# A change to a kernel

A Trainium2 kernel in Tile. Each change is traced through the code before it is run; then its result is given, and at the end why.

## The inputs

From the reference program:

~~~python
D_MODEL = 1024
BATCH = 1
SEQ = 1024
DEPTH = 2
N_HEADS = 16
N_KV_HEADS = 2
HEAD_DIM = 64
GROUP = N_HEADS // N_KV_HEADS
ROT_DIM = HEAD_DIM // 4
ROPE_THETA = 500000.0
WINDOW = 128
BLOCK = 128
CONV_CH = D_MODEL // 2
CONV_WIDTH = 31
D_FF = -(-(8 * D_MODEL) // (3 * 256)) * 256
EPS = 1e-6
Q_W = N_HEADS * HEAD_DIM
KV_W = N_KV_HEADS * HEAD_DIM
IN_W = Q_W + 2 * KV_W + 2 * CONV_CH + 2 * D_MODEL
SPLITS = tuple(int(s) for s in np.cumsum([Q_W, KV_W, KV_W, CONV_CH, CONV_CH, D_MODEL])[:])
kernel_name = "hybrid_swa_sink_conformer_gated"
_drawn_inputs = setup_inputs
def setup_inputs(seed: int = 0) -> dict:
    key = jax.random.key(seed)
    ks = jax.random.split(key, 16)
    f32 = jnp.float32
    def nrm(k, shape, scale):
        return jax.random.normal(k, shape, f32) * scale
    return {
        "x": nrm(ks[0], (BATCH, SEQ, D_MODEL), 1.0),
        "norm_mix": 1.0 + nrm(ks[1], (DEPTH, D_MODEL), 0.02),
        "w_in": nrm(ks[2], (DEPTH, D_MODEL, IN_W), D_MODEL ** -0.5),
        "q_norm": 1.0 + nrm(ks[3], (DEPTH, HEAD_DIM), 0.02),
        "k_norm": 1.0 + nrm(ks[4], (DEPTH, HEAD_DIM), 0.02),
        "sinks": nrm(ks[5], (DEPTH, N_HEADS), 0.5),
        "conv_w": nrm(ks[6], (DEPTH, CONV_WIDTH, CONV_CH), CONV_WIDTH ** -0.5),
        "conv_b": nrm(ks[7], (DEPTH, CONV_CH), 0.02),
        "conv_ln_g": 1.0 + nrm(ks[8], (DEPTH, CONV_CH), 0.02),
        "conv_ln_b": nrm(ks[9], (DEPTH, CONV_CH), 0.02),
        "w_conv_out": nrm(ks[10], (DEPTH, CONV_CH, D_MODEL), CONV_CH ** -0.5),
        "w_out": nrm(ks[11], (DEPTH, D_MODEL, D_MODEL), D_MODEL ** -0.5),
        "norm_ffn": 1.0 + nrm(ks[12], (DEPTH, D_MODEL), 0.02),
        "w_gate_up": nrm(ks[13], (DEPTH, D_MODEL, 2 * D_FF), D_MODEL ** -0.5),
        "w_down": nrm(ks[14], (DEPTH, D_FF, D_MODEL), D_FF ** -0.5),
    }
def setup_inputs(seed=0):
    import zlib
    import numpy as np
    out = dict(_drawn_inputs(seed))
    spreads = {}
    factors = {'norm_mix': 4.544,
     'q_norm': 8.0,
     'k_norm': 8.0,
     'sinks': 28.707,
     'conv_b': 3.132,
     'conv_ln_g': 5.149,
     'conv_ln_b': 5.727,
     'norm_ffn': 2.893}
    for name, (base, spread) in spreads.items():
        noise = np.random.default_rng([zlib.crc32(name.encode()), seed]).standard_normal(out[name].shape)
        drawn = base * np.exp(spread * noise) if base else spread * noise
        out[name] = __import__('jax').numpy.asarray(drawn.astype(out[name].dtype))
    for name, factor in factors.items():
        out[name] = (out[name] * factor).astype(out[name].dtype)
    return out
~~~

## The kernel

This version passes the check below.

~~~python
import heapq
import itertools
from contextlib import ExitStack
import numpy as np
import concourse.bass as bass
import concourse.tile as tile
from concourse import mybir
from concourse.masks import make_identity
from concourse._compat import with_exitstack
F32 = mybir.dt.float32
F32R = mybir.dt.float32r
U32 = mybir.dt.uint32
AF = mybir.ActivationFunctionType
ALU = mybir.AluOpType
AX = mybir.AxisListType
PSUM = bass.MemoryType.PSUM
DRAM = bass.MemoryType.DRAM
P = 128
T = 1024
D = 1024
DEPTH = 2
KD = D // P
NB = T // P
HD = 64
NH = 16
CC = 4
CW = 31
DFF = 2816
NF = DFF // P
EPS = 1e-6
NEG = -1.0e30
HALF = 512
V_GM = 0
V_GF = 8
V_GQ = 16
V_GK = 17
V_CB = 18
V_LG = 22
V_LB = 26
V_CWT = 30
V_SK = V_CWT + CC * CW
NV = V_SK + NH
W_Q, W_K, W_V, W_U, W_UG, W_GA, W_GB = 0, 8, 9, 10, 14, 18, 26
@with_exitstack
def trunk(ctx, tc, xT, win, wcv, wout, wgu, wdn, vecs, cosT, sinT, outT):
    nc = tc.nc
    def pool(name, bufs=1, space=None, stack=None):
        kw = dict(name=name, bufs=bufs, reuse_waits="tile")
        if space is not None:
            kw["space"] = space
        if space is DRAM:
            kw.pop("reuse_waits")
        return (stack or ctx).enter_context(tc.tile_pool(**kw))
    cst = pool("cst")
    hlp = pool("hl")
    wp = pool("w")
    tp = pool("t")
    sm = pool("sm", 2)
    dp = pool("dp", 1, DRAM)
    psm = pool("psm", 1, PSUM)
    order = ctx.enter_context(tc.manual_schedule(engines=MAN))
    ident = cst.tile([P, P], F32, name="ident")
    make_identity(nc, ident)
    onesD = cst.tile([P, 1], F32, name="onesD")
    nc.gpsimd.memset(onesD, 1.0 / D)
    onesC = cst.tile([P, 1], F32, name="onesC")
    nc.gpsimd.memset(onesC, 1.0 / HALF)
    onesmat = cst.tile([P, P], F32, name="onesmat")
    nc.gpsimd.memset(onesmat, 1.0)
    meanmat = cst.tile([P, P], F32, name="meanmat")
    nc.gpsimd.memset(meanmat, 1.0 / HALF)
    blk1 = cst.tile([P, 2], F32, name="blk1")
    nc.gpsimd.memset(blk1, 0.0)
    nc.gpsimd.memset(blk1[0:HD, 0:1], 1.0)
    nc.gpsimd.memset(blk1[HD:P, 1:2], 1.0)
    mprev = cst.tile([P, P], F32, name="mprev")
    nc.gpsimd.memset(mprev, 1.0)
    nc.gpsimd.affine_select(out=mprev, in_=mprev, pattern=[[1, P]], compare_op=ALU.is_gt,
                            fill=0.0, base=0, channel_multiplier=-1)
    mneg = cst.tile([P, P], F32, name="mneg")
    nc.gpsimd.memset(mneg, 0.0)
    nc.gpsimd.affine_select(out=mneg, in_=mneg, pattern=[[-1, P]], compare_op=ALU.is_ge,
                            fill=NEG, base=0, channel_multiplier=1)
    mhalf = cst.tile([P, 16], F32, name="mhalf")
    nc.gpsimd.memset(mhalf, -0.5)
    vec = []
    for l in range(DEPTH):
        v = cst.tile([P, NV], F32, name=f"vec{l}")
        if l == 0:
            nc.scalar.dma_start(v, vecs[l])
        vec.append(v)
    ct = cst.tile([P, T], F32, name="ct")
    st_ = cst.tile([P, T], F32, name="st_")
    wseq = []
    wends = []
    for l in range(DEPTH):
        for j in INPROJ:
            wseq.append((win[l, j], KD * P))
        for i in range(8):
            wseq.append((wcv[l, i], CC * P))
        for e in range(KD):
            wseq.append((wout[l, e], KD * P))
        for group in FGROUPS:
            for f in group:
                wseq.append((wgu[l, f], KD * P))
                wseq.append((wgu[l, NF + f], KD * P))
            prev = FGROUPS[FGROUPS.index(group) - 1] if group[0] else ()
            for f in prev:
                wseq.append((wdn[l, f], D))
        for f in FGROUPS[-1]:
            wseq.append((wdn[l, f], D))
        wends.append(len(wseq))
    raws, ready, given = [], [], [0, 0, 0]
    extra = []
    def fetch(limit=len(wseq)):
        while given[2] < limit and given[2] <= given[0] + (AHEAD2 if extra else AHEAD) + 1:
            src, n = wseq[given[2]]
            raw = wp.tile([P, n], F32, tag="raw", bufs=WRAW, name="raw")
            nc.sync.dma_start(raw, src)
            raws.append(raw)
            given[2] += 1
        while given[1] < given[2] and given[1] <= given[0] + (AHEAD2 if extra else AHEAD):
            n = wseq[given[1]][1]
            raw = raws.pop(0)
            more = extra and given[1] < extra[1] and given[1] % 2
            if more:
                wh = extra[0].tile([P, n], F32R, tag="wh2", bufs=2, name="wh2")
                wl = extra[0].tile([P, n], F32R, tag="wl2", bufs=2, name="wl2")
            else:
                wh = wp.tile([P, n], F32R, tag="wh", bufs=WHI, name="wh")
                wl = wp.tile([P, n], F32R, tag="wl", bufs=WLO, name="wl")
            nc.scalar.copy(wh, raw)
            nc.gpsimd.tensor_tensor(out=wl, in0=raw, in1=wh.bitcast(F32), op=ALU.subtract)
            ready.append((wh, wl))
            given[1] += 1
    def next_w():
        fetch()
        given[0] += 1
        return ready.pop(0)
    clock = [0]
    events = []
    serial = itertools.count()
    def at(when, fn):
        heapq.heappush(events, (when, next(serial), fn))
    def after(n, fn):
        at(clock[0] + n, fn)
    busy = set()
    turn = [0]
    def when_free(bank, n, fn):
        def go():
            if bank in busy:
                after(0.25, go)
            else:
                fn()
        after(n, go)
    def tick():
        clock[0] += 1
        while events and events[0][0] <= clock[0]:
            heapq.heappop(events)[2]()
    def flush():
        while events:
            heapq.heappop(events)[2]()
    def mm3(ps, w, wc, x, first, last):
        wh, wl = w
        xh, xl = x
        for j, (a, b) in enumerate(((wh, xh), (wh, xl), (wl, xh))):
            for n in range(2):
                sl = slice(n * HALF, (n + 1) * HALF)
                nc.tensor.matmul(ps[:, sl], a[:, wc], b[:, sl],
                                 start=first and j == 0, stop=last and j == 2)
    def pstile(wide=False):
        turn[0] = (turn[0] + 1) % 3 if wide else 0
        if wide and turn[0] == 2:
            return psm.tile([P, 4, 2 * P], F32, tag="S", bufs=1, name="ps").rearrange("p a b -> p (a b)")
        return psm.tile([P, T], F32, tag="ps", bufs=2, name="ps")
    def ps_pT(name):
        return psm.tile([P, HALF], F32, tag="pT", bufs=1, name=name)
    def ps_o(name):
        return psm.tile([P, HALF], F32, tag="po", bufs=1, name=name)
    def dense(xs, wide=False):
        w = next_w()
        ps = pstile(wide)
        n = len(xs)
        for k in range(n):
            mm3(ps, w, slice(k * P, (k + 1) * P), xs[k], k == 0, k == n - 1)
            if k < n - 1:
                tick()
        return ps
    def t4(name):
        return tp.tile([P, T], F32, tag="t4", bufs=T4, name=name)
    def pair(tag_i):
        h = hlp.tile([P, T], F32R, tag="hl", bufs=16, name=f"h{tag_i}")
        l_ = hlp.tile([P, T], F32R, tag="hl", bufs=16, name=f"l{tag_i}")
        return h, l_
    def split_plain(x, i):
        h, l_ = pair(i)
        nc.scalar.copy(h, x)
        nc.vector.tensor_tensor(out=l_, in0=x, in1=h.bitcast(F32), op=ALU.subtract)
        return h, l_
    def split_g(x, g, i):
        h, l_ = pair(i)
        nc.scalar.activation(h, x, AF.Copy, scale=g)
        nc.vector.scalar_tensor_tensor(out=l_, in0=x, scalar=g, in1=h.bitcast(F32),
                                       op0=ALU.mult, op1=ALU.subtract)
        return h, l_
    def sumsq(acc, x, e, first=False, add=None):
        sq = acc if e == 0 else t4("sq")
        if first:
            nc.gpsimd.tensor_tensor(out=sq, in0=x, in1=x, op=ALU.mult)
        else:
            nc.scalar.activation(sq, x, AF.Square)
        if e > 0:
            (add or nc.gpsimd).tensor_tensor(out=acc, in0=acc, in1=sq, op=ALU.add)
    def tokmean(pss, acc, ones):
        for b in range(NB):
            nc.tensor.matmul(pss[:, b:b + 1], acc[:, b * P:(b + 1) * P], ones, start=True, stop=True)
        return pss[:, 0:NB]
    def rsqrt_eps(pss, out):
        tmp = sm.tile([P, NB], F32, tag="rse", name="rse")
        nc.vector.tensor_scalar(out=tmp, in0=pss, scalar1=1.0, scalar2=EPS, op0=ALU.mult, op1=ALU.add)
        nc.gpsimd.tensor_tensor(out=out, in0=tmp, in1=mhalf[:, 0:NB], op=ALU.pow)
        return tmp
    def diag(r):
        dg = t4("dg")
        nc.vector.tensor_tensor(out=dg.rearrange("p (b c) -> p b c", b=NB),
                                in0=ident.unsqueeze(1).broadcast_to([P, NB, P]),
                                in1=r.unsqueeze(2).broadcast_to([P, NB, P]), op=ALU.mult)
        return dg
    def bcast_half(pb, dg, out, n):
        sl = slice(n * HALF, (n + 1) * HALF)
        nc.tensor.matmul(pb, onesmat, dg[:, sl], start=True, stop=True)
        nc.scalar.copy(out[:, sl], pb)
    xsp = None
    for l in range(DEPTH):
        vl = vec[l]
        def V(c, n=1):
            return vl[:, c:c + n]
        acc = t4("acc")
        xs = []
        if l == 0:
            ins = ExitStack()
            ip = pool("ip", 1, None, ins)
            xin = [ip.tile([P, T], F32, name=f"xi{e}") for e in range(KD)]
            with tc.manual_schedule(engines={mybir.EngineType.SP}):
                fetch(1)
                for e in range(KD):
                    nc.sync.dma_start(xin[e], xT[e])
                    if e == 0:
                        fetch(2)
                nc.sync.dma_start(vec[1], vecs[1])
                nc.sync.dma_start(ct, cosT)
                nc.sync.dma_start(st_, sinT)
        for e in range(KD):
            x = xin[e] if l == 0 else xacc[e]
            if l > 0:
                nc.sync.dma_start(xsp[e], x)
            xs.append(split_g(x, V(V_GM + e), f"x{e}"))
            sumsq(acc, x, e, l == 0, nc.vector if l == 0 else None)
        if l == 0:
            ins.close()
        if l > 0:
            extra.clear()
            ffn.close()
        mix = ExitStack()
        mp = pool("mp", 1, None, mix)
        e64 = mp.tile([P, NB], F32, name="e64")
        R = mp.tile([P, T], F32, name="R")
        lsum = mp.tile([P, T], F32, name="lsum")
        yd = [dp.tile([P, T], F32, name=f"yd{l}_{c}") for c in range(CC)]
        zd = [dp.tile([P, T], F32, name=f"zd{l}_{c}") for c in range(CC)]
        mA = [dp.tile([P, T], F32, name=f"mA{l}_{i}") for i in range(8)]
        sB = [dp.tile([P, T], F32, name=f"sB{l}_{i}") for i in range(8)]
        att = ExitStack()
        ap_ = pool("ap", 1, None, att)
        rot = ap_.tile([P, T], F32, name="rot")
        nc.gpsimd.memset(rot, 0.0)
        def norm_a():
            rtok = sm.tile([P, NB], F32, tag="rtok", name="rtok")
            msx = rsqrt_eps(tokmean(ps_o("pss"), acc, onesD), rtok)
            nc.vector.tensor_scalar(out=e64, in0=msx, scalar1=HD * EPS, scalar2=None, op0=ALU.mult)
            dg = diag(rtok)
            [when_free('pT', 3 + 2 * n, lambda n=n: bcast_half(ps_pT("pb"), dg, R, n)) for n in range(2)]
        def inproj():
            return dense(xs)
        def rope(src):
            for h in range(2):
                o = h * HD
                nc.sync.dma_start(rot[o:o + 8], src[o + 8:o + 16])
                nc.sync.dma_start(rot[o + 8:o + 16], src[o:o + 8])
            nc.gpsimd.tensor_tensor(out=src, in0=src, in1=ct, op=ALU.mult)
            nc.gpsimd.tensor_tensor(out=rot, in0=rot, in1=st_, op=ALU.mult)
        def headnorm(sq, f):
            pss = ps_o("pssh")
            for b in range(NB):
                nc.tensor.matmul(pss[:, 2 * b:2 * b + 2], sq[:, b * P:(b + 1) * P], blk1,
                                 start=True, stop=True)
            ssb = sm.tile([P, NB, 2], F32, tag="ssb", name="ssb")
            nc.vector.tensor_tensor(out=ssb, in0=pss[:, 0:16].rearrange("p (b h) -> p b h", h=2),
                                    in1=e64.unsqueeze(2).broadcast_to([P, NB, 2]), op=ALU.add)
            nc.gpsimd.tensor_tensor(out=f, in0=ssb.rearrange("p b h -> p (b h)"), in1=mhalf, op=ALU.pow)
            return ssb
        def rope_add(src):
            nc.vector.tensor_tensor(out=src, in0=src, in1=rot, op=ALU.add)
        kh = [ap_.tile([P, T], F32R, name=f"kh{h}") for h in range(2)]
        kl = [ap_.tile([P, T], F32R, name=f"kl{h}") for h in range(2)]
        vv = ap_.tile([P, NB, 2, P], F32R, name="vv")
        def keys(ps):
            k32 = t4("k32")
            nc.scalar.activation(k32, ps, AF.Copy, scale=V(V_GK))
            sq = t4("sqh")
            nc.scalar.activation(sq, ps, AF.Square)
            rope(k32)
            f8 = sm.tile([P, 16], F32, tag="f8", name="f8")
            def norm():
                fk = sm.tile([P, 16], F32, tag="fk", name="fk")
                headnorm(sq, fk)
                nc.vector.tensor_scalar(out=f8, in0=fk, scalar1=8.0, scalar2=None, op0=ALU.mult)
            def turn(g):
                pt = ps_pT("ptk")
                for b in range(4):
                    bb = 4 * g + b
                    nc.tensor.transpose(pt[:, b * P:(b + 1) * P], k32[:, bb * P:(bb + 1) * P], ident)
                kd = t4("kd")
                kdv = kd.rearrange("p (b h) -> p b h", b=8)
                for d in range(2):
                    nc.vector.tensor_tensor(
                        out=kdv[:, :, d * HD:(d + 1) * HD],
                        in0=pt.rearrange("p (b h) -> p b h", b=8),
                        in1=f8[:, 8 * g:8 * g + 8].unsqueeze(2).broadcast_to([P, 8, HD]), op=ALU.mult)
                when_free('po', 3, lambda: back(g, kdv, 0))
                when_free('po', 4, lambda: back(g, kdv, 1))
            def back(g, kdv, h):
                pk = ps_o("pk")
                for b in range(4):
                    nc.tensor.transpose(pk[:, b * P:(b + 1) * P], kdv[:, 2 * b + h, :], ident)
                sl = slice(g * HALF, (g + 1) * HALF)
                nc.scalar.copy(kh[h][:, sl], pk)
                nc.vector.tensor_tensor(out=kl[h][:, sl], in0=pk, in1=kh[h][:, sl].bitcast(F32),
                                        op=ALU.subtract)
            when_free('po', 6, norm)
            after(7, lambda: rope_add(k32))
            when_free('pT', 10, lambda: turn(0))
            when_free('pT', 13, lambda: turn(1))
        def values(ps):
            v32 = t4("v32")
            nc.vector.tensor_tensor(out=v32, in0=ps, in1=R, op=ALU.mult)
            def turn(g):
                pt = ps_pT("ptv")
                for b in range(4):
                    bb = 4 * g + b
                    nc.tensor.transpose(pt[:, b * P:(b + 1) * P], v32[:, bb * P:(bb + 1) * P], ident)
                ptv = pt.rearrange("p (b h d) -> p b h d", b=4, h=2)
                vs = vv[:, 4 * g:4 * g + 4]
                for h in range(2):
                    nc.scalar.copy(vs[:, :, h, 0:HD], ptv[:, :, h, :])
                    nc.vector.tensor_tensor(out=vs[:, :, h, HD:P], in0=ptv[:, :, h, :],
                                            in1=vs[:, :, h, 0:HD].bitcast(F32), op=ALU.subtract)
            when_free('pT', 3, lambda: turn(0))
            when_free('pT', 6, lambda: turn(1))
        held_u = {}
        avals = {}
        def conv_u(c, ps):
            ur = t4("ur")
            nc.vector.tensor_tensor(out=ur, in0=ps, in1=R, op=ALU.mult)
            held_u[c] = ur
        def conv_g(c, ps):
            ug = t4("ug")
            nc.vector.tensor_tensor(out=ug, in0=ps, in1=R, op=ALU.mult)
            nc.scalar.activation(ug, ug, AF.Sigmoid)
            a = ap_.tile([P, T + CW - 1], F32, tag="a", bufs=2, name="a")
            nc.gpsimd.memset(a[:, 0:CW - 1], 0.0)
            nc.gpsimd.tensor_tensor(out=a[:, CW - 1:], in0=held_u.pop(c), in1=ug, op=ALU.mult)
            after(6, lambda: avals.update({c: a}))
        def conv_taps():
            for c in range(CC):
                while c not in avals:
                    yield 0
                a = avals.pop(c)
                w0 = V_CWT + c * CW
                y = ap_.tile([P, T], F32, tag="y", bufs=1, name="y")
                nc.vector.tensor_scalar(out=y, in0=a[:, 0:T], scalar1=V(w0), scalar2=V(V_CB + c),
                                        op0=ALU.mult, op1=ALU.add)
                yield 1
                for j in range(1, CW):
                    nc.vector.scalar_tensor_tensor(out=y, in0=a[:, j:j + T], scalar=V(w0 + j),
                                                   in1=y, op0=ALU.mult, op1=ALU.add)
                    if j == CW - 1:
                        if c == 0:
                            nc.scalar.copy(lsum, y)
                        else:
                            nc.gpsimd.tensor_tensor(out=lsum, in0=lsum, in1=y, op=ALU.add)
                        nc.sync.dma_start(yd[c], y)
                    yield 1
            while True:
                yield 0
        taps = conv_taps()
        conv_done = [0]
        def tap(when):
            if next(taps):
                conv_done[0] += 1
                when += TS
            else:
                when += 0.5
            if conv_done[0] < CC * CW:
                at(when, lambda: tap(when))
            else:
                when_free('pT', LN1, ln_mean)
        def ln_mean():
            ys = {}
            def load(c):
                ys[c] = ap_.tile([P, T], F32, tag="a", bufs=2, name="y")
                nc.sync.dma_start(ys[c], yd[c])
            def mean(n):
                sl = slice(n * HALF, (n + 1) * HALF)
                pb = ps_pT("pmu")
                nc.tensor.matmul(pb, meanmat, lsum[:, sl], start=True, stop=True)
                nc.scalar.copy(lsum[:, sl], pb)
            def center(c):
                y = ys[c]
                nc.vector.tensor_tensor(out=y, in0=y, in1=lsum, op=ALU.subtract)
                sq = s2 if c == 0 else t4("sq")
                nc.scalar.activation(sq, y, AF.Square)
                nc.sync.dma_start(yd[c], y)
                if c > 0:
                    after(2, lambda: nc.vector.tensor_tensor(out=s2, in0=s2, in1=sq, op=ALU.add))
                if c < 2:
                    load(c + 2)
            def var():
                rln = sm.tile([P, NB], F32, tag="rln", name="rln")
                rsqrt_eps(tokmean(ps_o("pssl"), s2, onesC), rln)
                load(0)
                load(1)
                def spread():
                    dg = diag(rln)
                    for n in range(2):
                        when_free('pT', 1.5 + 2 * n, lambda n=n: bcast_half(ps_pT("pb"), dg, lsum, n))
                after(4, spread)
                for c in range(CC):
                    after(10 + LC[c], lambda c=c: out(c))
            def out(c):
                y = ys[c]
                nc.vector.tensor_tensor(out=y, in0=y, in1=lsum, op=ALU.mult)
                nc.scalar.activation(y, y, AF.Silu, bias=V(V_LB + c), scale=V(V_LG + c))
                nc.sync.dma_start(zd[c], y)
                if c < 2:
                    load(c + 2)
            s2 = ap_.tile([P, T], F32, tag="y", bufs=1, name="s2")
            load(0)
            load(1)
            mean(0)
            when_free('pT', 2, lambda: mean(1))
            for c in range(CC):
                after(4 + LC[c], lambda c=c: center(c))
            when_free('po', 4 + LC[3] + 6, var)
        qready = {}
        def queries(i, ps):
            q32 = t4("q32")
            nc.scalar.activation(q32, ps, AF.Copy, scale=V(V_GQ))
            sq = t4("sqh")
            nc.scalar.activation(sq, ps, AF.Square)
            rope(q32)
            fq = sm.tile([P, 16], F32, tag="fq", bufs=3, name="fq")
            nfq = sm.tile([P, 16], F32, tag="nfq", bufs=3, name="nfq")
            sr = sm.tile([P, NB, 2], F32, tag="sr", bufs=3, name="sr")
            qs = [ap_.tile([P, T], F32R, tag="qs", bufs=QSB, name=f"qs{h}") for h in range(2)]
            def norm():
                ssb = headnorm(sq, fq)
                def finish():
                    nc.vector.tensor_scalar(out=nfq, in0=fq, scalar1=-1.0, scalar2=None, op0=ALU.mult)
                    nc.vector.tensor_tensor(out=sr.rearrange("p b h -> p (b h)"),
                                            in0=ssb.rearrange("p b h -> p (b h)"), in1=fq, op=ALU.mult)
                    nc.vector.tensor_tensor(
                        out=sr, in0=sr,
                        in1=V(V_SK + 2 * i, 2).unsqueeze(1).broadcast_to([P, NB, 2]), op=ALU.mult)
                after(5, finish)
            def split():
                rope_add(q32)
                for h in range(2):
                    hi = slice(h * HD, (h + 1) * HD)
                    lo = slice((1 - h) * HD, (2 - h) * HD)
                    nc.scalar.copy(qs[h][hi], q32[hi])
                for h in range(2):
                    hi = slice(h * HD, (h + 1) * HD)
                    lo = slice((1 - h) * HD, (2 - h) * HD)
                    after(1.5 + h, lambda hi=hi, lo=lo, h=h: nc.vector.tensor_tensor(
                        out=qs[h][lo], in0=q32[hi], in1=qs[h][hi].bitcast(F32), op=ALU.subtract))
            when_free('po', QN, norm)
            after(QSP, split)
            at(clock[0] + QSP + 3.2, lambda: qready.update({i: (fq, nfq, sr, qs)}))
        Av = {}
        def unit_s(i, j):
            fq, nfq, sr, qs = qready[i]
            hk = i // 4
            if j == 0:
                Av[i] = ap_.tile([P, T], F32, tag="A", bufs=AB, name="A")
            S = psm.tile([P, 4, 2 * P], F32, tag="S", bufs=1, name="S")
            for n in range(4):
                b, h = 2 * j + n // 2, n % 2
                qb = qs[h][:, b * P:(b + 1) * P]
                c0 = P if b == 0 else 0
                ks = slice(b * P - P + c0, (b + 1) * P)
                nc.tensor.matmul(S[:, n, c0:], qb, kh[hk][:, ks], start=True, stop=False)
                nc.tensor.matmul(S[:, n, c0:], qb, kl[hk][:, ks], start=False, stop=True)
            sc = ap_.tile([P, 4, P + 1], F32, tag="sc", bufs=SCB, name="sc")
            nc.gpsimd.tensor_copy(sc[:, :, P], sr[:, 2 * j:2 * j + 2].rearrange("p b h -> p (b h)"))
            f0 = 2 if j == 0 else 0
            nc.scalar.copy(sc[:, f0:, 0:P], S[:, f0:, P:])
            den = sm.tile([P, 4], F32, tag="den", bufs=3, name="den")
            def top():
                if j == 0:
                    nc.vector.tensor_tensor(out=sc[:, 0:2, 0:P], in0=S[:, 0:2, P:],
                                            in1=mneg.unsqueeze(1).broadcast_to([P, 2, P]), op=ALU.add)
                nc.vector.copy_predicated(
                    sc[:, f0:, 0:P], mprev.bitcast(U32).unsqueeze(1).broadcast_to([P, 4 - f0, P]),
                    S[:, f0:, 0:P])
                mx = sm.tile([P, 4], F32, tag="mx", name="mx")
                nc.vector.tensor_reduce(out=mx, in_=sc, axis=AX.X, op=ALU.max)
                nm = sm.tile([P, 4], F32, tag="nm", name="nm")
                nc.vector.tensor_tensor(out=nm, in0=mx, in1=nfq[:, 4 * j:4 * j + 4], op=ALU.mult)
                for n in range(4):
                    nc.scalar.activation(sc[:, n], sc[:, n], AF.Exp, bias=nm[:, n:n + 1],
                                         scale=fq[:, 4 * j + n:4 * j + n + 1], accum_out=den[:, n:n + 1])
            def norm():
                ri = sm.tile([P, 4], F32, tag="ri", name="ri")
                nc.vector.reciprocal(ri, den)
                for n in range(4):
                    nc.scalar.activation(sc[:, n, 0:P], sc[:, n, 0:P], AF.Copy, scale=ri[:, n:n + 1])
            after(T1, top)
            after(T2, norm)
            when_free('pT', TD, lambda: unit_t(i, j, sc))
        def unit_t(i, j, sc):
            busy.add('pT')
            pt = ps_pT("pT").rearrange("p (n q) -> p n q", n=4)
            for n in range(4):
                nc.tensor.transpose(pt[:, n], sc[:, n, 0:P], ident)
            ph = ap_.tile([P, 4, P], F32R, tag="ph", bufs=1, name="ph")
            nc.scalar.copy(ph, pt)
            pl = ap_.tile([P, 4, P], F32R, tag="pl", bufs=1, name="pl")
            after(0.6, lambda: masks(i, j, pt, ph, pl))
        def masks(i, j, pt, ph, pl):
            nc.vector.tensor_tensor(out=pl, in0=pt, in1=ph.bitcast(F32), op=ALU.subtract)
            busy.remove('pT')
            own = []
            for k, src in enumerate((ph, pl)):
                mo = ap_.tile([P, 4, P], F32R, tag=f"mo{k}", bufs=1, name="mo")
                nc.gpsimd.affine_select(out=mo, in_=src.bitcast(F32), pattern=[[0, 4], [1, P]],
                                        compare_op=ALU.is_ge, fill=0.0, base=0, channel_multiplier=-1)
                own.append(mo)
                nc.gpsimd.affine_select(out=src, in_=src.bitcast(F32), pattern=[[0, 4], [-1, P]],
                                        compare_op=ALU.is_gt, fill=0.0, base=0, channel_multiplier=1)
            when_free('po', AD - 0.6, lambda: unit_o(i, j, own, (ph, pl)))
        def unit_o(i, j, own, prv):
            hk = i // 4
            A = Av[i]
            busy.add('po')
            po = ps_o("po")
            for bi in range(2):
                b = 2 * j + bi
                terms = [(b, own[0]), (b, own[1])]
                if b > 0:
                    terms += [(b - 1, prv[0]), (b - 1, prv[1])]
                for n, (kb, pm) in enumerate(terms):
                    nc.tensor.matmul(po[:, bi * 2 * P:(bi + 1) * 2 * P], vv[:, kb, hk, :],
                                     pm[:, 2 * bi:2 * bi + 2].rearrange("p n q -> p (n q)"),
                                     start=n == 0, stop=n == len(terms) - 1)
            pov = po.rearrange("p (b h q) -> p b h q", b=2, h=2)
            sh = sm.tile([P, 2, P], F32, tag="sh", bufs=1, name="sh")
            nc.scalar.copy(sh[0:HD], pov[HD:P, :, 0, :])
            nc.scalar.copy(sh[HD:P], pov[0:HD, :, 1, :])
            av = A[:, 2 * j * P:(2 * j + 2) * P].rearrange("p (b q) -> p b q", b=2)
            def add():
                for h in range(2):
                    hs = slice(h * HD, (h + 1) * HD)
                    nc.vector.tensor_tensor(out=av[hs], in0=pov[hs, :, h, :], in1=sh[hs], op=ALU.add)
                busy.remove('po')
                done_o.add((i, j))
            after(1.2, add)
        gheld = {}
        def gate(ps):
            g = t4("g")
            nc.vector.tensor_tensor(out=g, in0=ps, in1=R, op=ALU.mult)
            nc.scalar.activation(g, g, AF.Sigmoid)
            return g
        done_o = set()
        def mul_a(i):
            if (i, 3) not in done_o:
                after(1, lambda: mul_a(i))
                return
            g = gheld.pop(i)
            nc.gpsimd.tensor_tensor(out=g, in0=g, in1=Av.pop(i), op=ALU.mult)
            nc.sync.dma_start(mA[i], g)
        wk, wv = next_w(), next_w()
        psk = pstile()
        psv = psm.tile([P, 4, 2 * P], F32, tag="S", bufs=1, name="psv").rearrange("p a b -> p (a b)")
        for k in range(KD):
            for w, ps in ((wk, psk), (wv, psv)):
                mm3(ps, w, slice(k * P, (k + 1) * P), xs[k], k == 0, k == KD - 1)
            if k < KD - 1:
                tick()
        after(NA, norm_a)
        dve = ExitStack()
        dve.enter_context(tc.manual_schedule(engines={mybir.EngineType.DVE}))
        keys(psk)
        tick()
        def project(j):
            ps = inproj()
            if j < W_K:
                queries(j, ps)
            elif W_U <= j < W_UG:
                conv_u(j - W_U, ps)
            elif W_UG <= j < W_GA:
                conv_g(j - W_UG, ps)
            elif W_GA <= j < W_GB:
                gheld[j - W_GA] = gate(ps)
                mul_a(j - W_GA)
            else:
                nc.sync.dma_start(sB[j - W_GB], gate(ps))
        for idx, j in enumerate(INPROJ[2:-TAIL]):
            if idx == 0:
                after(NV_, lambda: values(psv))
            project(j)
            if idx == 1:
                tap(clock[0] + 2)
            if idx == 2:
                start = clock[0] + S0
                for n in range(32):
                    at(start + SP * n, lambda n=n: unit_s(n // 4, n % 4))
            tick()
        while events:
            tick()
        assert conv_done[0] == CC * CW
        dve.close()
        att.close()
        zp_s = ExitStack()
        zp = pool("zp", 1, None, zp_s)
        zs = []
        for c in range(CC):
            z = zp.tile([P, T], F32, tag="z", bufs=4, name="z")
            nc.sync.dma_start(z, zd[c])
            zh = zp.tile([P, T], F32R, name=f"zh{c}")
            nc.scalar.copy(zh, z)
            zl = zp.tile([P, T], F32R, name=f"zl{c}")
            nc.vector.tensor_tensor(out=zl, in0=z, in1=zh.bitcast(F32), op=ALU.subtract)
            zs.append((zh, zl))
        for j in INPROJ[-TAIL:]:
            project(j)
            tick()
        ms = []
        for i in range(8):
            ga = zp.tile([P, T], F32, tag="ga", bufs=3, name="ga")
            nc.sync.dma_start(ga, mA[i])
            gb = zp.tile([P, T], F32, tag="gb", bufs=3, name="gb")
            nc.sync.dma_start(gb, sB[i])
            ps = dense(zs, True)
            nc.vector.tensor_tensor(out=gb, in0=ps, in1=gb, op=ALU.mult)
            nc.vector.tensor_tensor(out=gb, in0=gb, in1=ga, op=ALU.add)
            ms.append(split_plain(gb, f"m{i}"))
        zp_s.close()
        mix.close()
        ffn = ExitStack()
        fp = pool("fp", 1, None, ffn)
        extra[:] = [fp, wends[l]]
        xacc = [fp.tile([P, T], F32, name=f"xa{e}") for e in range(KD)]
        for e in range(KD):
            nc.sync.dma_start(xacc[e], xT[e] if l == 0 else xsp[e])
            ps = dense(ms, True)
            nc.vector.tensor_tensor(out=xacc[e], in0=xacc[e], in1=ps, op=ALU.add)
            tick()
        acc = t4("acc")
        xs = []
        for e in range(KD):
            xs.append(split_g(xacc[e], V(V_GF + e), f"f{e}"))
            sumsq(acc, xacc[e], e, False, nc.vector if e == KD - 1 else None)
        R = fp.tile([P, T], F32, name="R")
        def fnorm():
            rtok = sm.tile([P, NB], F32, tag="rtok", name="rtok")
            rsqrt_eps(tokmean(ps_o("pss"), acc, onesD), rtok)
            dg = diag(rtok)
            for n in range(2):
                after(4 + 2 * n, lambda n=n: bcast_half(ps_pT("pb"), dg, R, n))
        after(FN, fnorm)
        def down(group, acts, last=False):
            wds = [next_w() for _ in group]
            n = len(group)
            for e in range(KD):
                we = slice(e * P, (e + 1) * P)
                if last and e == KD - 1:
                    for h in range(2):
                        sl = slice(h * HALF, (h + 1) * HALF)
                        ps = (ps_pT, ps_o)[h]("pl")
                        prods = [(wds[c][i][:, we], acts[c][j][:, sl])
                                 for c in range(n) for i, j in ((0, 0), (0, 1), (1, 0))]
                        for k, (w, x) in enumerate(prods):
                            nc.tensor.matmul(ps, w, x, start=k == 0, stop=k == 3 * n - 1)
                        nc.vector.tensor_tensor(out=xacc[e][:, sl], in0=xacc[e][:, sl], in1=ps, op=ALU.add)
                        nc.sync.dma_start(outT[e][:, sl], xacc[e][:, sl])
                    continue
                ps = pstile(True)
                for c in range(n):
                    mm3(ps, wds[c], we, acts[c], c == 0, c == n - 1)
                nc.vector.tensor_tensor(out=xacc[e], in0=xacc[e], in1=ps, op=ALU.add)
                if last:
                    nc.sync.dma_start(outT[e], xacc[e])
                tick()
        pend = None
        for group in FGROUPS:
            acts = []
            for f in group:
                psg = dense(xs, True)
                tick()
                psu = dense(xs, True)
                tick()
                def evac(psg=psg, psu=psu, acts=acts):
                    g = t4("g")
                    nc.vector.tensor_tensor(out=g, in0=psg, in1=R, op=ALU.mult)
                    nc.scalar.activation(g, g, AF.Silu)
                    u = t4("u")
                    nc.vector.tensor_tensor(out=u, in0=psu, in1=R, op=ALU.mult)
                    nc.gpsimd.tensor_tensor(out=g, in0=g, in1=u, op=ALU.mult)
                    ah = fp.tile([P, T], F32R, tag="ah", bufs=2 * G, name="ah")
                    nc.scalar.copy(ah, g)
                    al = fp.tile([P, T], F32R, tag="al", bufs=2 * G, name="al")
                    nc.vector.tensor_tensor(out=al, in0=g, in1=ah.bitcast(F32), op=ALU.subtract)
                    acts.append((ah, al))
                evac()
            if pend is not None:
                down(*pend)
            pend = (group, acts)
        if l == DEPTH - 1:
            down(*pend, last=True)
            ffn.close()
        else:
            down(*pend)
            xsp = [dp.tile([P, T], F32, name=f"xsp{e}") for e in range(KD)]
G = 2
FGROUPS = [tuple(range(f, min(f + G, NF))) for f in range(0, NF, G)]
_u = [W_U + c for c in range(CC)]
_ug = [W_UG + c for c in range(CC)]
_ga = [W_GA + i for i in range(8)]
_gb = [W_GB + i for i in range(8)]
INPROJ = [W_K, W_V, _u[0], _ug[0], 0, _u[1], _ug[1], 1, _gb[0], _u[2], 2, _ug[2], _ga[0], 3, _gb[1], _ga[1],
          4, _u[3], _ga[2], 5, _ug[3], _ga[3], 6, _gb[2], _ga[4], 7, _gb[3], _ga[5], _gb[4], _gb[5],
          _ga[6], _ga[7], _gb[6], _gb[7]]
_E = mybir.EngineType
MAN = {_E.PE}
AB = 2
AHEAD = 1
AHEAD2 = 2
TD, AD = 7.5, 5.5
S0 = 16
SP = 6.0
TAIL = 2
T1, T2, SCB = 2.2, 3.5, 2
QSP = 7
TS = 1.42
LN1 = 7
LC = (0, 2, 7, 9)
NA = 2
NV_ = 7
FN = 6
QN = 5
QSB = 4
WRAW, WHI, WLO, T4 = 2, 3, 2, 4
def _tables():
    inv = (500000.0 ** (-np.arange(0, 16, 2) / 16)).astype(np.float32)
    ang = np.arange(T, dtype=np.float32)[:, None] * inv[None, :]
    c = np.cos(ang.astype(np.float64)).astype(np.float32).T
    s = np.sin(ang.astype(np.float64)).astype(np.float32).T
    ct = np.ones((P, T), np.float32)
    st = np.zeros((P, T), np.float32)
    for o in (0, HD):
        ct[o:o + 8] = c
        ct[o + 8:o + 16] = c
        st[o:o + 8] = -s
        st[o + 8:o + 16] = s
    return ct, st
def _tiles(w, k, n):
    L = w.shape[0]
    return np.ascontiguousarray(
        w.reshape(L, k, P, n, P).transpose(0, 3, 2, 1, 4).reshape(L, n, P, k * P))
def _layout(i):
    i = {k: np.asarray(v) for k, v in i.items()}
    vecs = np.zeros((DEPTH, P, NV), np.float32)
    for l in range(DEPTH):
        v = vecs[l]
        v[:, V_GM:V_GM + 8] = i["norm_mix"][l].reshape(8, P).T
        v[:, V_GF:V_GF + 8] = i["norm_ffn"][l].reshape(8, P).T
        v[:, V_GQ] = np.tile(i["q_norm"][l], 2)
        v[:, V_GK] = np.tile(i["k_norm"][l], 2)
        v[:, V_CB:V_CB + CC] = i["conv_b"][l].reshape(CC, P).T
        v[:, V_LG:V_LG + CC] = i["conv_ln_g"][l].reshape(CC, P).T
        v[:, V_LB:V_LB + CC] = i["conv_ln_b"][l].reshape(CC, P).T
        v[:, V_CWT:V_CWT + CC * CW] = i["conv_w"][l].reshape(CW, CC, P).transpose(2, 1, 0).reshape(P, CC * CW)
        v[:, V_SK:V_SK + NH] = np.broadcast_to(i["sinks"][l][None, :], (P, NH))
    ct, st = _tables()
    return dict(
        xT=np.ascontiguousarray(i["x"][0].T).reshape(KD, P, T),
        win=_tiles(i["w_in"], KD, 34),
        wcv=_tiles(i["w_conv_out"], CC, 8),
        wout=_tiles(i["w_out"], KD, 8),
        wgu=_tiles(i["w_gate_up"], KD, 2 * NF),
        wdn=np.ascontiguousarray(i["w_down"]).reshape(DEPTH, NF, P, D),
        vecs=vecs, cosT=ct, sinT=st,
    )
def kernel(**inputs):
    import concourse.bacc as _bacc
    from concourse.bass_utils import run_bass_kernel_spmd as _run
    nc = _bacc.Bacc("TRN2", target_bir_lowering=False, num_devices=1)
    arrays = _layout(inputs)
    args = {}
    for name, a in arrays.items():
        args[name] = nc.dram_tensor(name, a.shape, F32, kind="ExternalInput").ap()
    args["outT"] = nc.dram_tensor("outT", (KD, P, T), F32, kind="ExternalOutput").ap()
    with tile.TileContext(nc, schedule_with_timeline_sim=True) as tc:
        trunk(tc, **args)
    r = _run(nc, [arrays], core_ids=[0])
    return np.ascontiguousarray(r.results[0]["outT"].reshape(D, T).T).reshape(1, T, D)
~~~

## The check

Each version is built for the chip and then run in the instruction-level simulator with its race detector on. The run must end, and the outputs must be finite and agree with the reference within bounds. A version can fail by a data race, a semaphore race, a deadlock, NaN or inf, wrong values, a read of memory that it has not written, or a refusal by the build. The simulator fills memory that was never written with NaN and refuses most reads of bytes that still belong to an earlier tile. Tile gives a tile its slot at its first write; tiles of one tag take their slots in the order in which the code first writes them, while other ready work may be reordered; a deadlock over slots is found when the kernel is built. The race detector takes semaphore waits and drains, with what follows from them, as order. Queue order serves between TensorE's matmuls and transposes, except in the row-tile case below; on another engine it does not order a compute instruction's write after an earlier compute instruction's read, whatever the distance. It also counts as data races, when nothing orders them, two engines on one PSUM bank and 32-partition quadrant, reads included; two matmuls from different row tiles of one tiling mode into one bank and quadrant; and two Pool instructions in which different Q7 cores both read or both write the same 16 partitions, the cores being counted from each operand's start partition. A wait on an engine's compute instruction covers its earlier compute instructions. Most reads of SBUF or PSUM bytes last written under another tensor's name are refused, padding included.

## Change 1, to the kernel above

~~~diff
--- before.py
+++ after.py
@@ -112,11 +112,16 @@
         wends.append(len(wseq))
     raws, ready, given = [], [], [0, 0, 0]
     extra = []
+    first = []
     def fetch(limit=len(wseq)):
         while given[2] < limit and given[2] <= given[0] + (AHEAD2 if extra else AHEAD) + 1:
             src, n = wseq[given[2]]
             raw = wp.tile([P, n], F32, tag="raw", bufs=WRAW, name="raw")
-            nc.sync.dma_start(raw, src)
+            if given[2] == 0:
+                nc.sync.dma_start(raw[:, 0:W0], src[:, 0:W0])
+                first.append((raw, src))
+            else:
+                nc.sync.dma_start(raw, src)
             raws.append(raw)
             given[2] += 1
         while given[1] < given[2] and given[1] <= given[0] + (AHEAD2 if extra else AHEAD):
@@ -129,8 +134,9 @@
             else:
                 wh = wp.tile([P, n], F32R, tag="wh", bufs=WHI, name="wh")
                 wl = wp.tile([P, n], F32R, tag="wl", bufs=WLO, name="wl")
-            nc.scalar.copy(wh, raw)
-            nc.gpsimd.tensor_tensor(out=wl, in0=raw, in1=wh.bitcast(F32), op=ALU.subtract)
+            for c in ((slice(0, W0), slice(W0, n)) if given[1] == 0 else (slice(0, n),)):
+                nc.scalar.copy(wh[:, c], raw[:, c])
+                nc.gpsimd.tensor_tensor(out=wl[:, c], in0=raw[:, c], in1=wh[:, c].bitcast(F32), op=ALU.subtract)
             ready.append((wh, wl))
             given[1] += 1
     def next_w():
@@ -246,6 +252,8 @@
                 for e in range(KD):
                     nc.sync.dma_start(xin[e], xT[e])
                     if e == 0:
+                        raw, src = first.pop()
+                        nc.sync.dma_start(raw[:, W0:], src[:, W0:])
                         fetch(2)
                 nc.sync.dma_start(vec[1], vecs[1])
                 nc.sync.dma_start(ct, cosT)
@@ -760,6 +768,7 @@
 FN = 6
 QN = 5
 QSB = 4
+W0 = 2 * P
 WRAW, WHI, WLO, T4 = 2, 3, 2, 4
 def _tables():
     inv = (500000.0 ** (-np.arange(0, 16, 2) / 16)).astype(np.float32)
~~~

### Trace

1. The diff, hunk by hunk.
 - Hunk 1 adds the list `first`. It also makes the load of weight 0 (`given[2] == 0`) cover only `raw[:, 0:W0]`, and stores `(raw, src)` in `first`. Tag `raw` has two buffers.
 - Hunk 2 splits the conversion of weight 0 (`given[1] == 0`) into columns 0:W0 and W0:n. Each part is one ACT copy into `wh` and one Pool subtract into `wl`. Every other weight takes one slice 0:n.
 - Hunk 3 runs in layer 0 after the load of `xin[0]`. It pops `first` and loads `raw[:, W0:]` from `src[:, W0:]`, ahead of `fetch(2)`.
 - Hunk 4 sets `W0 = 2 * P` = 256.

2. Names and shapes. `W0` is a module constant defined before `kernel` runs, so `trunk` finds it when called. `wseq[0]` is `(win[0, W_K], KD * P)`, so `n` = 1024 and `src` is [128, 1024]. The slices are 0:256 (1 KiB per partition) and 256:1024 (3 KiB per partition). They meet at 256 with neither gap nor overlap. `mm3` and `sumsq` have a parameter also called `first`, but neither uses the list, so nothing is shadowed where it matters. `first.pop()` runs once, at l == 0 and e == 0, after the single append, so the list is not empty.

3. Operand legality. The ACT copy reads F32 SBUF and writes F32R SBUF, as before, with a narrower free range. The Pool subtract reads `raw[:, c]` and `wh[:, c].bitcast(F32)`, both in SBUF, and writes SBUF. Start addresses are multiples of 4 bytes, and PSUM is not involved. The SP loads are plain copies without a cast, with 128 partitions outermost. No operand is refused here.

4. Run `fetch(1)` by hand, with `given` = [0, 0, 0] and `extra` empty. The first loop tests `given[2] < limit`, 0 < 1, and 0 <= 0 + 1 + 1, so it enters. `raw` is created, and `nc.sync.dma_start(raw[:, 0:W0], src[:, 0:W0])` writes columns 0:256. That is the tile's first write, so the slot is given here. The pair goes into `first`, `raws` holds the tile, and `given[2]` = 1. The second test, 1 < 1, is false and the loop ends.

5. Does the conversion loop of the same call wait for a later call? Its condition is `given[1] < given[2] and given[1] <= given[0] + (AHEAD2 if extra else AHEAD)`: 0 < 1, and 0 <= 0 + 1. Both are true, and `limit` does not appear in it. The body therefore runs inside `fetch(1)`, before control returns to the `for e in range(KD)` loop.

6. The body at `given[1] == 0`. `raw = raws.pop(0)` is the tile with only columns 0:256 written. `more` is falsy, since `extra` is the empty list, so `wh` and `wl` come from `wp`. The slices are (0:256) and (256:1024).
 - Slice one: `nc.scalar.copy(wh[:, 0:256], raw[:, 0:256])` follows the partial load and depends on it. That is sound.
 - Slice two: `nc.scalar.copy(wh[:, 256:1024], raw[:, 256:1024])` is issued now. The Pool subtract after it reads the same `raw` columns.

7. Who has written `raw[:, 256:1024]` by then? The only writer is `nc.sync.dma_start(raw[:, W0:], src[:, W0:])` in hunk 3. It is issued after `fetch(1)` returned and after the load of `xin[0]`. Tile's dependencies follow the order in which the code issues instructions. The earlier copy has no producer for those columns, and the later load is a write after a read that waits for the copy and the subtract.

8. Could a scheduler put the load first anyway? `tc.manual_schedule(engines={mybir.EngineType.SP})` fixes the SP order and leaves ACT and Pool free to move. A recorded write-after-read edge from copy to load forbids the load going ahead of the copy. So the order is read, then write, on every schedule.

9. What lies in those bytes? `wp` is opened at the start of the trunk and stays open. This is the first tile of tag `raw`, so no earlier tile of that tag filled columns 256:1024, and nothing printed memsets the slot. The copy reads 768 columns per partition that were never written. If such a read were let through, the fill value is NaN. `wh` and `wl` of the K weight would then hold NaN from column 256 on, and k-tiles 2 to 7 of `mm3` would carry it into `psk`. The late load would not help, as nothing converts `raw` again and `given[1]` is already 1.

10. The remaining places.
 - `fetch(2)` at e == 0: `given[2]` = 1 takes the `else` branch with a full load into the second `raw` buffer, and `given[1]` = 1 <= 1 converts one whole slice. Correct.
 - Third `raw` tile: it takes the first buffer again and must wait for every accessor of weight 0's `raw`, the late load among them. That load waits only for the step 6 reads, so no cycle forms.
 - `given[1] == 0` and `given[2] == 0` never recur, as both counters only grow, so layer 1 is untouched.
 - Two SP loads into disjoint columns of one tile need no order between them.
 - Space: no tile is new or larger.

11. Weighing. Slots, shapes, names and the later weights hold up. One fault stands and is certain on every schedule: inside `fetch(1)` the conversion of columns 256:1024 is issued before the only load that fills them. Tile turns that into an ordered write after read, so it is no race, and there is no cycle of waits. The first thing met is the read of unwritten bytes of `raw`; NaN further on would be its consequence. The forecast is a refused or flagged read of memory never written.

Verdict before the run: it reads memory that it has not written, or goes out of bounds (chance of passing: 2 in 100).

### Result

The version read memory that it had not written, or went out of bounds.

~~~text
RuntimeError: Attempt to read data for sbuf tensor raw_123 (id: 28) accessed memory that's uninitialized
~~~

## Trying a fix

Steps 5 to 7 already found this: the refused sbuf tensor `raw_123` is likely weight 0's `raw`, whose slice W0:n is converted inside `fetch(1)`. The repair must issue that slice's copy and subtract after the late load, into the same `wh` and `wl`, before `fetch(2)`.

~~~diff
--- before.py
+++ after.py
@@ -135,7 +135,7 @@
                 wh = wp.tile([P, n], F32R, tag="wh", bufs=WHI, name="wh")
                 wl = wp.tile([P, n], F32R, tag="wl", bufs=WLO, name="wl")
-            for c in ((slice(0, W0), slice(W0, n)) if given[1] == 0 else (slice(0, n),)):
-                nc.scalar.copy(wh[:, c], raw[:, c])
-                nc.gpsimd.tensor_tensor(out=wl[:, c], in0=raw[:, c], in1=wh[:, c].bitcast(F32), op=ALU.subtract)
+            c = slice(0, W0 if given[1] == 0 else n)
+            nc.scalar.copy(wh[:, c], raw[:, c])
+            nc.gpsimd.tensor_tensor(out=wl[:, c], in0=raw[:, c], in1=wh[:, c].bitcast(F32), op=ALU.subtract)
             ready.append((wh, wl))
             given[1] += 1
@@ -255,4 +255,8 @@
                         raw, src = first.pop()
                         nc.sync.dma_start(raw[:, W0:], src[:, W0:])
+                        wh, wl = ready[0]
+                        nc.scalar.copy(wh[:, W0:], raw[:, W0:])
+                        nc.gpsimd.tensor_tensor(out=wl[:, W0:], in0=raw[:, W0:],
+                                                in1=wh[:, W0:].bitcast(F32), op=ALU.subtract)
                         fetch(2)
                 nc.sync.dma_start(vec[1], vecs[1])
~~~

Every column of `raw` is now loaded before it is read, and `ready[0]` is still weight 0, since `next_w` runs later. Both halves of `wh` and `wl` are issued before any matmul. The third `raw` tile waits only for earlier accessors, so no cycle appears, and no tile is added. A remaining risk is how Tile follows partial writes across the two halves, which the kernel already uses on other tiles. A pass is expected. Chance of passing: 92 in 100.

The patched version passed the check.

The run confirms that converting columns W0:n after their load clears the refusal; the patched version was not run on a chip. The patch cures the fault: weight 0 is still loaded and converted in two parts, with the load of `xin[0]` between the part loads. It gives up nothing of the change. Another place to mend is `fetch` itself, by issuing both part loads before its conversion loop and dropping the late load, but unless the load of `xin[0]` is issued between them that would put the second part ahead of the load of `xin[0]` and so take back the order that the change set out to make.

## Why change 1 failed

The deciding rule comes from the check and from the order of the code: bytes must be written before they are read, and Tile takes dependencies in the order traced, so a load issued after a read cannot feed it. In the kernel before the change, one full `nc.sync.dma_start(raw, src)` preceded the copy.

By the code, a chip would convert leftover bytes into k-tiles 2 to 7 of the K weight, and nothing reconverts them: harm, not run.

The trace in hindsight. Step 5 decided it, steps 6 and 7 carried it to the unwritten columns, and step 8 ruled out a reordering. The message settles the doubt in step 9: the read itself is refused, before any NaN is seen. It does not name the reading instruction; the second-slice ACT copy is the likely one. No second fault showed.

To carry over. When a load is split and its second part is issued later, run the helper that issues the first part to its end, and check that nothing inside that same call reads the bytes of the second part. A consumer of the first part's bytes alone may stay there, as in the patch.
